# A change to a kernel

A Trainium2 kernel in raw Bass. Each change is traced through the code before it is run; then its result is given, and at the end why.

## The inputs

From the reference program:

~~~python
D_MODEL = 1024
BATCH = 1
SEQ = 128
DEPTH = 1
DEC_BATCH = 1
DEC_SEQ = 1024
PAST_LEN = 128
GRID_W = 64
ML_HEADS = 4
ML_DK = 128
ML_DV = 128
ML_WIDTH = ML_HEADS * ML_DV
HG_HEADS = 4
HG_DK = 128
HG_DV = 128
HG_WIDTH = HG_HEADS * HG_DV
AT_HEADS = 8
AT_KV_HEADS = 2
AT_GROUP = AT_HEADS // AT_KV_HEADS
AT_HD = 64
AT_WIDTH = AT_HEADS * AT_HD
N_BRANCH = 3
BRANCH_W = ML_WIDTH
FFN_HIDDEN = -(-8 * D_MODEL // (3 * 256)) * 256
CHUNK = 64
Q_BLOCK = 128
ROPE_THETA = 10000.0
EPS = 1e-6
IN_SIZES = (ML_HEADS * ML_DK, ML_HEADS * ML_DK, ML_WIDTH, ML_WIDTH, 2 * 2 * ML_HEADS,
            HG_HEADS * HG_DK, 2 * HG_HEADS * HG_DK, HG_WIDTH, HG_WIDTH,
            AT_HEADS * AT_HD, AT_KV_HEADS * AT_HD, AT_KV_HEADS * AT_HD, N_BRANCH * D_MODEL)
IN_COLS = 2 * ML_HEADS * ML_DK + 2 * ML_WIDTH + 4 * ML_HEADS + 3 * HG_HEADS * HG_DK + 2 * HG_WIDTH + (AT_HEADS + 2 * AT_KV_HEADS) * AT_HD + N_BRANCH * D_MODEL
~~~

The reference program's inputs, by name, type and shape:

~~~text
x_prompt: float32 [1, 128, 1024]
x_sample: float32 [1, 1024, 1024]
c: float32 [1, 1024]
cache_k: float32 [1, 1, 128, 2, 64]
cache_v: float32 [1, 1, 128, 2, 64]
state_ml_C: float32 [1, 1, 2, 4, 128, 128]
state_ml_n: float32 [1, 1, 2, 4, 128]
state_ml_m: float32 [1, 1, 2, 4]
state_hg_S: float32 [1, 1, 2, 4, 128, 128]
c_ctx: float32 [1024]
w_ada: float32 [1, 1024, 6144]
b_ada: float32 [1, 6144]
norm1_g: float32 [1, 1024]
norm2_g: float32 [1, 1024]
w_in: float32 [1, 1024, 8464]
ml_gate_b: float32 [1, 2, 2, 4]
ml_norm_g: float32 [1, 512]
hg_lb_logits: float32 [1, 2, 512]
hg_norm_g: float32 [1, 512]
q_norm_g: float32 [1, 64]
k_norm_g: float32 [1, 64]
w_branch: float32 [1, 3, 512, 1024]
w_out: float32 [1, 1024, 1024]
w_ffn_in: float32 [1, 1024, 5632]
w_ffn_out: float32 [1, 2816, 1024]
final_g: float32 [1024]
~~~

## The kernel

This version passes the check below. Parts that the changes do not touch are left out, as marked.

~~~python
from contextlib import ExitStack
import concourse.bass as bass
import numpy as np
from concourse import mybir
F32 = mybir.dt.float32
F32R = mybir.dt.float32r
I32 = mybir.dt.int32
BF16 = mybir.dt.bfloat16
ALU = mybir.AluOpType
ACT = mybir.ActivationFunctionType
AX = mybir.AxisListType
P = 128
# ... lines 13 to 47 left out
class Phase:
# ... lines 49 to 56 left out
    def sb(self, name, shape, dt=F32):
        return self.stack.enter_context(self.nc.sbuf_tensor(f"{self.tag}_{name}", shape, dt))
    def sem(self, name):
        handle = self.nc.alloc_semaphore(f"{self.tag}_{name}")
# ... lines 61 to 98 left out
def front(nc, g):
    io, ps = g.io, g.ps
    WL = 2 * P
    WK = WL + 16
# ... lines 103 to 105 left out
    with Phase(nc, "prj") as ph:
# ... lines 107 to 131 left out
        SPLITS = ([(0, k) for k in range(KH)] + [(1, k) for k in range(KH)] + [(2, 0)]
                  + [(0, k) for k in range(KH, KD)] + [(1, k) for k in range(KH, KD)] + [(2, k) for k in range(1, KD)])
        nth = lambda n, k: SPLITS.index((n, k)) + 1
# ... lines 135 to 142 left out
        xs_done, turned, turn_ev, h_full, h_split = (ph.sem(n) for n in ("xs_done", "turned", "turn_ev", "h_full", "h_split"))
# ... lines 144 to 171 left out
        blk_width = lambda b: WK if b == 0 else 512
        def w_source(b, s):
            if b == 0:
                return io["w_tok_last"][:, s * 4 * WK:(s + 1) * 4 * WK]
# ... lines 176 to 178 left out
        def _(sp):
# ... lines 180 to 244 left out
        def _(gp):
            gp.memset(g.ident[:], 0.0).then_inc(pool, 1)
            gp.memset(half[:], -0.5).then_inc(pool, 1)
            gp.wait_ge(pool, 1)
            gp.affine_select(out=g.ident[:], in_=g.ident[:], compare_op=ALU.not_equal, fill=1.0,
# ... lines 250 to 263 left out
        def _(pe):
            def turn(n):
# ... lines 266 to 269 left out
                if gi_ == 2:
# ... lines 271 to 273 left out
                    else:
                        pe.wait_ge(h_full, nth(2, k - 2))
                else:
                    bank = n % 4
                    if n >= 4:
                        pe.wait_ge(turn_ev, n - 3)
                for i in range(nt):
                    mm = pe.transpose(ps[:, bank, i * P:(i + 1) * P], xt[:, t0 + i, k * P:(k + 1) * P], g.ident[:])
                mm.then_inc(turned, 1)
            def gate_step(n, k, tiles):
                pe.wait_ge(h_split, nth(n, k))
                for i in tiles:
                    mm = three_passes(pe, ps[:, BANK0[i], 0:WK], [x[:, k, i * P:i * P + P] for x in g.h],
                                      [x[0][:, k * WK:k * WK + WK] for x in w], k == 0, k == KD - 1)
                    if k == KD - 1:
                        mm.then_inc(t_mm, 1)
            def ada_product(n):
                pe.wait_ge(ada_in[n], 16)
                if n >= 2:
                    pe.wait_ge(row_done, n - 1)
                ada_rows(pe, g, ROWS[n % 2], ada[n]).then_inc(row_mm, 1)
            def ada_columns(n):
                pe.wait_ge(row_done, n + 1)
                ada_turn(pe, g, COLS, ADA[n], tst[n % 2]).then_inc(col_mm, 1)
            def tile(b, i):
                if i == 0:
                    pe.wait_ge(lo_done, w_count(UW[b][-1]))
                n = NT * (b - 1) + i
                bank = n % 6
                pe.wait_ge(t_ev, NT - 2 + min(n, 2) + max(n - 5, 0))
                width = blk_width(b)
                for k in range(KD):
                    mm = three_passes(pe, ps[:, bank, 0:width], [x[:, k, i * P:i * P + P] for x in g.h],
                                      [x[b % 2][:, k * width:k * width + width] for x in w], k == 0, k == KD - 1)
                mm.then_inc(t_mm, 1)
                if i == NT - 1:
                    pe.sem_inc(blk_done, 1)
            def gate_turn(j):
                if j == 0:
                    pe.wait_ge(mg_done, 2 * NT)
                    pe.wait_ge(t_ev, NT)
                if j >= 2:
                    pe.wait_ge(g_taken, j - 1)
                for t in range(3):
                    mm = pe.transpose(ps[0:GR, 6 + j % 2, t * P:t * P + P], mg[:, 3 * (j // 2) + t, j % 2, :], g.ident[:])
                mm.then_inc(g_mm, 1)
            def product(a, s):
                u = UA[a][s]
                pe.wait_ge(raw_in[u % NR], 16 * (u // NR + 1))
                if s == 0:
                    if a == 0:
                        pe.wait_ge(g_taken, 6)
                    else:
                        pe.wait_ge(arow_done, a)
                for k in range(4):
                    r = slice(32 * k, 32 * k + 32)
                    mm = pe.matmul(ps[r, 7, :], g.sc[:, 4 * s + k, :], raw[u % NR][:, 512 * k:512 * k + 512], start=s == 0, stop=s == 1)
                mm.then_inc(ada_used, 1)
            def gather(a):
                pe.wait_ge(arow_done, a + 1)
                if a < 4:
                    ada_turn(pe, g, COLS, a, arow).then_inc(turn_mm, 1)
                else:
                    pe.wait_ge(col_done, 1)
                    q = 32 * (a - 4)
                    pe.matmul(ps[q:q + 2, 6, :], g.sel[:], arow, start=True, stop=True).then_inc(sum_mm, 1)
            pe.wait_ge(ident_done, 1)
            pe.wait_ge(rows_in, 80)
            pe.transpose(VCOL, rows[:], g.ident[0:80, 0:80]).then_inc(vcol_mm, 1)
            pe.wait_ge(sc_done, 1)
            pe.wait_ge(sel_done, 1)
            for n in range(8):
                turn(n)
            ada_product(0)
            for n in range(8, 12):
                turn(n)
            ada_product(1)
            ada_columns(0)
            for n in range(12, 16):
                turn(n)
# ... lines 354 to 359 stand in the diff
            for k in range(KH):
                gate_step(1, k, (1, 2, 3, 4))
            ada_columns(2)
            ada_product(3)
# ... lines 364 to 369 stand in the diff
                gate_step(1, k, (1, 2, 3, 4))
                turn(14 + k)
            pe.wait_ge(mod_done, 2)
            pe.wait_ge(t_ev, 1)
            for k in range(KD):
                gate_step(2, k, (5, 6))
                if k < 2:
                    turn(22 + k)
            for i in (7, 8):
                pe.wait_ge(t_ev, i - 5)
                for k in range(KD):
                    gate_step(2, k, (i,))
            pe.sem_inc(blk_done, 1)
            for i in range(NT):
                tile(1, i)
                if i in (1, 3, 5):
                    gate_turn(i - 1)
                    gate_turn(i)
            for i in range(NT):
                tile(2, i)
            for b in range(3, TB):
                for i in range(NT):
                    tile(b, i)
                    for h, a in enumerate(BLOCKS.get(b, ())):
                        if i == 2 * h:
                            product(a, 0)
                            product(a, 1)
                        if i == 2 * h + 1:
                            gather(a)
            for b in range(TB, NB):
                f = b - TB
                pe.wait_ge(lo_done, w_count(UW[b][-1]))
                if f == 0:
                    pe.wait_ge(t_ev, NT * TB)
                for c in range(2):
                    if f:
                        pe.wait_ge(f_ev, 2 * f + c - 1)
                    for t in range(3):
                        for k in range(KD):
                            mm = three_passes(pe, ps[:, 3 * c + t, 0:TH], [x[b % 2][:, k * HALF + c * P:k * HALF + c * P + P] for x in w],
                                              [x[:, k, t * TH:t * TH + TH] for x in g.h], k == 0, k == KD - 1)
                    mm.then_inc(f_mm, 1)
                pe.sem_inc(blk_done, 1)
            pe.wait_ge(sum_done, 4)
            fill.multiply(pe, 1)
        @block.scalar
        def _(act):
            def square(i):
                if i:
                    act.wait_ge(squared, i)
                act.activation(junk, xt[:, i, :], ACT.Square, accum_out=ss[:, i:i + 1]).then_inc(squared, 1)
            def keep_turn(n):
                t0, nt = GROUPS[n // KD]
                act.wait_ge(turned, n + 1)
                act.activation(full[:, n % KD, t0 * P:(t0 + nt) * P], ps[:, n % 4, 0:nt * P], ACT.Copy).then_inc(turn_ev, 1)
            def modulate(n, k):
                t0, nt = GROUPS[n]
                at, who = slice(t0 * P, (t0 + nt) * P), min(n, 1)
                if n < 2:
                    if k == 0:
                        act.wait_ge(turn_ev, KD * n + KD)
                    x = full[:, k, at]
                else:
                    act.wait_ge(turned, 2 * KD + k + 1)
                    x = ps[:, 4 + k % 2, 0:nt * P]
                act.activation(full[:, k, at], x, ACT.Identity,
                               bias=g.mod[:, 1, k, who:who + 1], scale=g.mod[:, 0, k, who:who + 1]).then_inc(h_full, 1)
            def hi(b):
                width = 4 * blk_width(b)
                if b >= 2:
                    act.wait_ge(blk_done, b - 1)
                for s, u in enumerate(UW[b]):
                    act.wait_ge(raw_in[u % NR], 16 * (u // NR + 1))
                    act.activation(w[0][b % 2][:, width * s:width * s + width], raw[u % NR][:, 0:width], ACT.Copy).then_inc(hi_done, 1)
            FN = (ACT.Copy, ACT.Copy, ACT.Sigmoid, ACT.Copy, ACT.Silu, ACT.Copy)
            def put_tok(b, i):
                n = NT * b + i
                slot = n % 6
                bank = BANK0[i] if b == 0 else (n - NT) % 6
                width, col = (WL, 512 * NTB) if b == 0 else (512, 512 * b - 512)
# ... lines 450 to 526 left out
        def _(v):
# ... lines 528 to 540 left out
            def split(n, k):
                t0, nt = GROUPS[n]
                at = slice(t0 * P, (t0 + nt) * P)
                v.wait_ge(h_full, nth(n, k))
# ... lines 545 to 599 left out
            v.tensor_reduce(g.sel[:], g.ident[:].rearrange("p (j c) -> p c j", c=32)[:, 0:2, :], AX.X, ALU.add).then_inc(sel_done, 1)
# ... lines 601 to 652 left out
class Fill:
# ... lines 654 to 716 left out
    def multiply(self, pe, n):
        for _ in range(n):
# ... lines 719 to 747 left out
def mlstm(nc, g):
    io, ps = g.io, g.ps
# ... lines 750 to 752 left out
    with Phase(nc, "mls") as ph:
# ... lines 754 to 780 left out
        def _(sp):
# ... lines 782 to 820 left out
        def _(gp):
# ... lines 822 to 842 left out
        def _(pe):
            def scores(h, n):
# ... lines 845 to 853 left out
                for j in range(3):
                    c = slice(n * TH + j * P, n * TH + j * P + P)
                    mm = pe.transpose(ps[:, TR, j * P:(j + 1) * P], k[s][:, c], g.ident[:])
                mm.then_inc(sem["kt"], 1)
            def begin(h):
# ... lines 859 to 861 left out
                for j in range(NT):
                    mm = pe.transpose(ps[:, CT, 6 * j:6 * j + 6], r6[:, j * P:(j + 1) * P], g.ident[0:6, 0:6])
# ... lines 864 to 881 left out
            def work(h):
# ... lines 883 to 915 left out
                for t in range(NT):
                    mm = pe.transpose(ps[:, CA + t // 3, t % 3 * P:t % 3 * P + P], y[:, t, :], g.ident[:])
# ... lines 918 to 924 left out
        def _(act):
# ... lines 926 to 985 left out
        def _(v):
# ... lines 987 to 1065 left out
def hgrn(nc, g):
    io, ps = g.io, g.ps
    LEVELS = 8
    OUT = (4, 5, 6)
    with Phase(nc, "hgr") as ph:
# ... lines 1071 to 1096 left out
        def _(sp):
# ... lines 1098 to 1130 left out
        def _(gp):
# ... lines 1132 to 1147 left out
        def _(pe):
# ... lines 1149 to 1172 left out
            def work(h):
# ... lines 1174 to 1206 left out
                def turn(m):
# ... lines 1208 to 1214 left out
                    for j in range(3):
                        c = slice((first + j) * P, (first + j) * P + P)
                        mm = pe.transpose(ps[:, m % 2, j * P:j * P + P], kp[:, d, c], g.ident[:])
# ... lines 1218 to 1255 left out
                for t in range(NT):
                    mm = pe.transpose(ps[:, OUT[t // 3], t % 3 * P:t % 3 * P + P], hg[s][:, t, :], g.ident[:])
# ... lines 1258 to 1265 left out
        def _(act):
# ... lines 1267 to 1327 left out
        def _(v):
# ... lines 1329 to 1422 left out
def attention(nc, g):
    io, ps = g.io, g.ps
# ... lines 1425 to 1430 left out
    with Phase(nc, "att") as ph:
# ... lines 1432 to 1468 left out
        use = lambda i, k: 2 + 5 * i + k
        branch_unit = lambda u: (4 * (u // 12) + u % 4, u % 12 // 4)
        @block.sync
        def _(sp):
# ... lines 1473 to 1511 left out
        def _(gp):
# ... lines 1513 to 1536 left out
        def turn_queries(pe, kv, bank):
            for a in range(G):
                mm = pe.transpose(ps[:, bank, a * P:a * P + P], qpart[kv][:, a, 1:H2].bitcast(F32), g.ident[:])
            return mm
        def turn_shifts(pe, kv, bank):
            for a in range(G):
                mm = pe.transpose(ps[0:H1, bank, a * P:a * P + P], qpart[kv][:, a, 0:H1].bitcast(F32), g.ident[:])
            return mm
        @block.tensor
        def _(pe):
# ... lines 1547 to 1573 left out
            for part in range(2):
                rows = (P, H1)[part]
                for kv in range(KV):
                    for t0, nt in ((0, 4), (4, 4), (8, 2)):
                        if n >= 6:
                            pe.wait_ge(sem["kte"], n - 5)
                        for t in range(nt):
                            mm = pe.transpose(ps[0:rows, n % 6, t * P:t * P + P],
                                              kpart[part][:, t0 + t, kv, :].bitcast(F32), g.ident[:])
# ... lines 1583 to 1599 left out
            for c in range(AH):
                mm = pe.transpose(ps[:, 2 + c // G, c % G * P:c % G * P + P], prc[:, c * P:c * P + P], g.ident[:])
# ... lines 1602 to 1637 left out
            def output(u, i):
                pe.wait_ge(sem["on"], 2 * i + 1)
                pe.wait_ge(sem["pte"], u)
                for t in range(4):
                    mm = pe.transpose(ps[:, PT, t * P:t * P + P],
                                      y[:, 2 * t:2 * t + 2, :].rearrange("p h d -> p (h d)"), g.ident[:])
# ... lines 1644 to 1688 left out
        def _(act):
# ... lines 1690 to 1791 left out
        def _(v):
# ... lines 1793 to 1929 left out
def branch_tile(pe, ps, t, ws, y, banks=None, thirds=range(3)):
# ... lines 1931 to 1938 left out
def blend(nc, g):
    io, ps = g.io, g.ps
    KB, NB = 4, 3
    with Phase(nc, "mrg") as ph:
# ... lines 1943 to 1973 left out
        scaled, h_full, h_hi, h_lo = (ph.sem(n) for n in ("scaled", "h_full", "h_hi", "h_lo"))
# ... lines 1975 to 1982 left out
        def _(sp):
# ... lines 1984 to 2022 left out
        def _(gp):
# ... lines 2024 to 2035 left out
        def _(act):
# ... lines 2037 to 2084 left out
            def split(i):
                act.wait_ge(h_full, i + 1)
# ... lines 2087 to 2098 left out
        def _(v):
# ... lines 2100 to 2173 left out
            def modulated(i):
# ... lines 2175 to 2182 left out
                v.tensor_tensor(hm[i % 2], hm[i % 2], col(3), ALU.add).then_inc(h_full, 1)
# ... lines 2184 to 2200 left out
        def _(pe):
# ... lines 2202 to 2218 left out
            def turn(i):
# ... lines 2220 to 2222 left out
                for k in range(KD):
                    mm = pe.transpose(ps[:, 4 + 2 * (i % 2) + k // 4, k % 4 * P:k % 4 * P + P], xs[i % 2][:, k * P:k * P + P],
                                      g.ident[:])
# ... lines 2226 to 2259 left out
def ffn(nc, g):
    io, ps = g.io, g.ps
    with Phase(nc, "ffn") as ph:
# ... lines 2263 to 2288 left out
        def _(sp):
# ... lines 2290 to 2325 left out
        def _(gp):
# ... lines 2327 to 2333 left out
        def _(act):
# ... lines 2335 to 2415 left out
        def _(v):
# ... lines 2417 to 2529 left out
        def _(pe):
# ... lines 2531 to 2601 left out
def build(nc, io, outs):
    with ExitStack() as stack:
# ... lines 2604 to 2616 left out
        g.ps = stack.enter_context(nc.psum_tensor("ps", [P, 8, 512], F32))
        g.ident = sb("ident", [P, P])
# ... lines 2619 to 2623 left out
        def operand(hs, name):
            return [hs.enter_context(nc.sbuf_tensor(f"{name}_{n}", [P, KD, T], F32R)) for n in ("hi", "lo")]
# ... lines 2626 to 2724 left out
def kernel(**inputs):
# ... lines 2726 to 2734 left out
    y_prompt, y_sample, k, v, ml_s, ml_m, hg_s = (np.asarray(r[f"out_{name}"]) for name, _ in OUTS)
# ... lines 2736 to 2740 left out
~~~

## The check

Each version is built for the chip and then run in the instruction-level simulator with its race detector on. The run must end, and the outputs must be finite and agree with the reference within bounds. A version can fail by a data race, a semaphore race, a deadlock, NaN or inf, wrong values, a read of memory that it has not written, or a refusal by the build. The simulator fills memory that was never written with NaN and refuses most reads of bytes that still belong to an earlier tile.

## Change 1, to the kernel above

~~~diff
--- before.py
+++ after.py
@@ -354,6 +354,8 @@
             ada_columns(1)
             pe.wait_ge(turn_ev, 2 * KD)
             pe.wait_ge(lo_done, w_count(UW[0][-1]))
+            for _ in range(13):
+                pe.transpose(ps[:, 4, 0:P], g.ident[:], g.ident[:])
             for k in range(KH):
                 gate_step(0, k, (0,))
             ada_product(2)
@@ -364,6 +366,8 @@
             turn(16)
             ada_columns(3)
             turn(17)
+            for _ in range(16):
+                pe.matmul(ps[:, 6, P:P + WK], g.h[0][:, 0, 0:P], w[0][0][:, 0:WK], start=True, stop=True)
             for k in range(KH, KD):
                 gate_step(0, k, (0,))
             for k in range(KH, KD):
~~~

### Trace

1. Hunk 1, after `ada_columns(1)` and the waits on `turn_ev` and `lo_done`: thirteen PE transposes of `g.ident` into bank 4, columns 0:128, no increment. Hunk 2, after `turn(17)` and before the second half of `gate_step(0, k, (0,))`: sixteen matmuls into bank 6, columns 128:400 (WK = 272), `start=True, stop=True`, reading `g.h[0][:, 0, 0:P]` and `w[0][0][:, 0:WK]`, no increment.

2. Legality. The outputs are F32 in PSUM, 128 and 272 columns, each inside one 512-column bank; K = M = 128. `g.ident` was already waited for through `ident_done`. Operand forms match `gate_step`'s slices. Nothing here is refused on the printed lines.

3. Are hunk 2's operands written? `gate_step(0, 0, (0,))` has already waited `h_split >= nth(0, 0)`, and `lo_done >= w_count(UW[0][-1])` precedes it. `w[0][0]` is next rewritten by `hi(2)`, behind `blk_done >= 1`, which comes much later. The reads close.

4. Who owns bank 4 at hunk 1? Turns 0 to 15 use `n % 4`, banks 0 to 3. `modulate` group 2 reads `ps[:, 4 + k % 2]`, but turn(16) comes later. `ROWS`, `COLS`, `BANK0` definitions are left out, so usage must bound them.

5. `ada_columns(2)` waits row_done 3, then turn(16) writes bank 4; `ada_columns(3)` waits row_done 4, then turn(17) writes bank 5. That fits ROWS = (4, 5). Before hunk 1, `ada_columns(1)` waited `row_done >= 2`, so both row products were taken. `ada_product(2)` later writes after the transposes on the same engine; the Trainium skill says matmuls start and complete in program order. Bank 4 looks quiet.

6. Who owns bank 6 at hunk 2? Accumulations open there: tile 0 (k 0..3 done, 4..7 to come) and tiles 1, 2, 3, 4 started by `gate_step(1, k, (1, 2, 3, 4))`. That takes five banks. Banks 4 and 5 hold turns 16 and 17, which ACT may be reading or is about to read. The column bank COLS was written by `ada_columns(3)`. Five plus two plus one is eight: unless COLS shares a bank with one of these, no bank is idle, and bank 6 is either COLS or a live accumulator.

7. Which of them? Tile 7 waits t_ev 2 and tile 8 waits t_ev 3, so they reuse banks of tiles 1 and 2. In the later part `product` writes bank 7 and `gather` writes COLS; for a >= 4 it waits `col_done >= 1` before `pe.matmul(ps[q:q + 2, 6, :]...)`. A wait on the column reader before bank 6 points to COLS being in bank 6. The offset `P:P + WK` in the added line also suggests that small columns at the start of that bank are being stepped around.

8. Is the reader of COLS finished by hunk 2? `ada_columns(3)` ends with `.then_inc(col_mm, 1)`, and another engine takes the columns into `g.mod`. PE's next printed wait on that consumer is `pe.wait_ge(mod_done, 2)`, after all gate steps of groups 0 and 1. Between lies only turn(17), whose k < 2 branch is partly left out; in its place the printed code shows no column wait. `gate_step(0, KH, ...)` would wait for split data that needs the modulation, but it comes after the added matmuls.

9. So PE issues sixteen writes into bank 6, all 128 partitions, immediately behind the transpose of one column set, while the evacuating read of the same bank is released by `col_mm`. Disjoint columns do not help: the Trainium skill's PSUM page states that two engines on one bank × quadrant collide whether or not the bytes overlap, and asks for semaphore guards by bank. Sixteen 272-column matmuls last long enough to meet that read.

10. The alternative owner: if bank 6 held one of tiles 0 to 4, `start=True` would overwrite columns 128:272 of the partial sum and clear the bits, giving wrong values on a chip. Step 7 makes that less likely. Neither owner leaves the write harmless.

11. Semaphores: no increment was added, and every wait keeps its count; no deadlock follows.

12. Weighed: hunk 1 is expected to be clean. Hunk 2 is expected to meet the unordered read of the column bank, reported as a PSUM bank conflict; corrupted gate sums are the second possibility, depending on the left-out `COLS` and `BANK0`.

Verdict before the run: it fails with a data race (chance of passing: 10 in 100).

### Result

The version failed with a data race.

~~~text
PsumBankConflict: PSUM bank conflict (core 0): DVE READ(ps) and the earlier PE WRITE(ps) both use PSUM bank 6, partitions 0-31, and nothing orders them: the earlier instruction is PE instruction #186 and engine DVE is only synchronized with PE instructions through #166.
Prior Instruction I-434 :  PE Matmult out=[dt.float32@ps_set+3200:[[4096, 128], [1, 272]]] in=[dt.float32r@prj_whi0_set:[[4096, 128], [1, 272]], dt.float32r@h_hi_set:[[9216, 128], [1, 128]]] start_tensor_calc=True stop_tensor_calc=True tile_size=(128, 128) tile_position=(0, 0) 
Current Instruction I-3758 : DVE TensorTensor wait:S[prj_col_mm]>=4 out=[dt.float32@mcol_set+24:[[32, 128], [1, 8]]] in=[dt.float32@ps_set+3096:[[4096, 128], [1, 8]], dt.float32@vcol_set+12:[[80, 128], [1, 4], [0, 2]]] op=AluOpType.add  update:S[prj_dve]++1
~~~

## Trying a fix

Step 9 found it: the DVE `TensorTensor` behind `prj_col_mm >= 4` reads bank 6 at 3096 (columns 24:32), while PE instruction #186 writes 3200 (column 128). DVE knows PE only through #166. The sixteen matmuls need the column reader's completion, likely `mod_done >= 2`.

~~~diff
--- before.py
+++ after.py
@@ -367,4 +367,5 @@
             ada_columns(3)
             turn(17)
+            pe.wait_ge(mod_done, 2)
             for _ in range(16):
                 pe.matmul(ps[:, 6, P:P + WK], g.h[0][:, 0, 0:P], w[0][0][:, 0:WK], start=True, stop=True)
~~~

The second count of `mod_done` likely follows the DVE read of the fourth column set, so bank 6 is quiet when the sixteen matmuls start. All four column products precede the wait, and the second half of the gate steps likely needs the same modulation, so a deadlock is unlikely. The risks are a left-out producer of `mod_done` that waits on later PE work, and a bank 6 accumulator; both seem small. Chance of passing: 86 in 100.

The patched version passed the check.

The pass confirms that `pe.wait_ge(mod_done, 2)` orders the DVE read before the sixteen matmuls; the patched version was not run on a chip. It also shows that the likely reading of `mod_done`, a guess at left-out lines, was good enough. This cures the fault. It gives up the overlap of the added matmuls with the column read and with the work up to that count. No run tested hunk 1 alone.

## Why change 1 failed

The rule is the PSUM page's: two engines on one bank × quadrant collide even at disjoint columns, with error 1004 and mostly wrong reads. Before the change the printed lines put no PE write into the column bank between `ada_columns(3)` and the wait on `mod_done`, so PE needed no earlier wait on the column read; the sixteen matmuls are such writes, and they stood ahead of that wait. A chip would be harmed whenever the accesses overlap in time; not run there.

The trace in hindsight. The forecast was right. Steps 7 to 9 decided it. Step 9's "immediately behind the transpose of one column set" is false: `turn(17)` stands between. The ownership of bank 6 in steps 6 and 7 was inferred, because `COLS` and `BANK0` are left out; the message settles it. Step 10's alternative of a live accumulator is settled too: the patched version still writes bank 6 with `start=True` at that place and its values agree. Step 5's ROWS = (4, 5) rested on a guess and is not shown directly, but the patched version contains hunk 1 and passes, so hunk 1 raised no fault there, as step 12 expected.

To carry over. When PE work is added to a PSUM bank, find each read or write of the same bank and quadrant by another engine, and the wait that orders it before or after the new write; disjoint columns in the same bank and quadrant do not replace that order.
